# A change to a kernel

A Trainium2 kernel in raw Bass. Each change is traced through the code before it is run; then its result is given, and at the end why.

## The inputs

From the reference program:

~~~python
D_MODEL = 1024
BATCH = 1
SEQ = 256
DEPTH = 1
N_FOX_HEADS = 8
FOX_HEAD_DIM = 64
FOX_WIDTH = N_FOX_HEADS * FOX_HEAD_DIM
N_DIFF_HEADS = 4
DIFF_QK_DIM = 64
DIFF_V_DIM = 2 * DIFF_QK_DIM
DIFF_QK_WIDTH = N_DIFF_HEADS * 2 * DIFF_QK_DIM
DIFF_WIDTH = N_DIFF_HEADS * DIFF_V_DIM
MIX_WIDTH = FOX_WIDTH + DIFF_WIDTH
IN_SIZES = (FOX_WIDTH, FOX_WIDTH, FOX_WIDTH, N_FOX_HEADS,
            DIFF_QK_WIDTH, DIFF_QK_WIDTH, DIFF_WIDTH)
IN_WIDTH = sum(IN_SIZES)
IN_SPLITS = tuple(int(v) for v in np.cumsum(IN_SIZES)[:-1])
ROPE_THETA = 500000.0
ROPE_DIM = DIFF_QK_DIM // 4
D_FF = 2816
FFN_RESIDUAL_WEIGHT = 0.5
Q_BLOCK = 128
RMS_EPS = 1e-6
HG_HEADS = 8
HG_DK = 128
HG_DV = 128
HG_WIDTH = HG_HEADS * HG_DK
HG_CHUNK = 64
AT_HEADS = 8
AT_DH = 128
AT_WIDTH = AT_HEADS * AT_DH
MOBA_BLOCK = 256
MOBA_TOPK = 3
Q_CHUNK = 16
REL_BUCKETS = 32
REL_MAX_DIST = 128
D_FF_2 = -(-8 * D_MODEL // (3 * 256)) * 256
N_BRANCH = 2
NORM_EPS = 1e-6
IN_COLS = sum(IN_SIZES_2)
def setup_inputs(seed=0):
    out = dict(first_inputs(seed))
    for name, value in second_inputs(seed + 1).items():
        if name != "x":
            out[name + "_2"] = value
    return out
def setup_inputs(seed=0):
    import zlib
    import numpy as np
    out = dict(_drawn_inputs(seed))
    spreads = {}
    factors = {'ffn1_post_g': 3.858,
     'mix_post_g': 3.547,
     'fox_forget_b': 8.0,
     'diff_lambda_q1': 8.0,
     'diff_subln_g': 4.626,
     'ffn2_pre_g': 5.476,
     'ffn2_post_g': 7.928,
     'attn_norm_g_2': 5.625,
     'hg_out_norm_g_2': 8.0,
     'q_norm_g_2': 8.0,
     'k_norm_g_2': 8.0,
     'rel_bias_table_2': 5.003,
     'ffn_norm_g_2': 5.363}
    for name, (base, spread) in spreads.items():
        noise = np.random.default_rng([zlib.crc32(name.encode()), seed]).standard_normal(out[name].shape)
        drawn = base * np.exp(spread * noise) if base else spread * noise
        out[name] = __import__('jax').numpy.asarray(drawn.astype(out[name].dtype))
    for name, factor in factors.items():
        out[name] = (out[name] * factor).astype(out[name].dtype)
    return out
~~~

## The kernel

This version passes the check below. Parts that the changes do not touch are left out, as marked.

~~~python
from contextlib import ExitStack
import numpy as np
import concourse.bass as bass
from concourse import mybir
F32 = mybir.dt.float32
F32R = mybir.dt.float32r
BF16 = mybir.dt.bfloat16
U8 = mybir.dt.uint8
ALU = mybir.AluOpType
ACT = mybir.ActivationFunctionType
AX = mybir.AxisListType.X
P = 128
S = 256
TT = S // P
D = 1024
# ... lines 16 to 19 left out
BLK = 512
RING = 3
PIECE = 2048
# ... lines 23 to 31 left out
TOEP = 384
AUG = 64 + 2
FQ, FK, FV, DQ, DK, DV, MIX = 0, 8 * AUG, 16 * AUG, 16 * AUG + 512, 16 * AUG + 1024, 16 * AUG + 1536, 16 * AUG + 2048
HQ, HF, HI, HG, AQ, AK, AV, G0, G1 = (1024 * n for n in range(9))
PROJ = 9 * 1024
# ... lines 37 to 51 left out
FILLS = [DIFF_FIRST if u == T_WOUT else BY_HALF if u in (T_FFN1, T_WOUT2) else BY_TILE for u in range(9)]
C_ID, C_TRI, C_ONES, C_MASK, C_COS, C_SIN = 0, 128, 256, 384, 512, 528
C_END = 544
HG_FIRST, HG_LEAD, MOBA_FIRST = 24, 2, 54
MOBA_Q_SQUARES = [46, 47]
WIN_GROUPS = [1, 0]
DIFF_FROM, DIFF_LEAD, DIFF_BEHIND = 12, (4, 2), (5, 2, 2)
FOX_LEAD = (3, 3)
FOX_BEHIND = {4: (1, 2), 5: (1, 1), 6: (1, 1), 7: (1, 0)}
BY_B, BY_J = [(0, 0), (0, 1), (1, 0), (1, 1)], [(0, 0), (1, 0), (0, 1), (1, 1)]
LEVELS = [1, 2, 4, 8, 16, 32, 64]
R_LAM, R_FB, R_END = 0, 256, 264
G_TURN, G_QG, G_KG, G_GAM, G_END = 0, 72, 73, 74, 90
def constants():
    c = np.zeros((P, C_END), np.float32)
    row, col = np.arange(P)[:, None], np.arange(P)[None, :]
    c[:, C_ID:C_ID + P] = row == col
    c[:, C_TRI:C_TRI + P] = row <= col
    c[:, C_ONES:C_ONES + P] = 1.0
    c[:, C_MASK:C_MASK + P] = np.where(col > row, MASKED, 0.0)
    inv = np.float32(ROPE_THETA) ** (-np.arange(0, 16, 2, dtype=np.float32) / np.float32(16))
    ang = np.arange(S, dtype=np.float32)[:, None] * inv[None, :].astype(np.float32)
# ... lines 74 to 82 stand in the diff
    large = exact + (np.log(nf / exact) / np.log(REL_MAX_DIST / exact) * (REL_BUCKETS - exact)).astype(np.int32)
    bucket = np.where(dist < exact, dist, np.minimum(large, REL_BUCKETS - 1))
    hot = (np.arange(REL_BUCKETS)[:, None] == bucket[None, :]).astype(np.float32)
    return c, lv, hot
def per(ap, m):
    n = ap.shape[1]
    return ap.rearrange("p (k o) -> p k o", o=1).to_broadcast([ap.shape[0], n, m])
def build(nc, x_d, wg_d, wu_d, wd_d, win_d, wout_d, win2_d, whg_d, wat_d, wout2_d,
          fixed_d, rows_d, post_d, rel_d, level_d, hot_d, out_d, row_d, skew_d):
    with ExitStack() as ctx:
        def sb(name, shape, dt=F32):
            return ctx.enter_context(nc.sbuf_tensor(name, shape, dt))
        def sem(name):
            return ctx.enter_context(nc.semaphore(name))
        x = sb("x", [P, TT, D])
        raw = sb("raw", [P, RING, PIECE])
        whi = sb("whi", [P, RING, PIECE], F32R)
        wlo = sb("wlo", [P, RING, PIECE], F32R)
        act_hi = sb("act_hi", [P, KT, S], F32R)
        act_lo = sb("act_lo", [P, KT, S], F32R)
# ... lines 103 to 109 stand in the diff
        mask16 = sb("mask16", [P, P], BF16)
        xs = sb("xs", [P, TT, D])
        tmp = sb("tmp", [P, 2, BLK])
        junk = sb("junk", [P, D], BF16)
        post = sb("post", [P, D])
        with nc.sbuf_tensor("proj_rounded", [P, TT, PROJ], F32R) as proj_rounded:
            pass
        proj = sb("proj", [P, TT, PROJ])
        fgw = sb("fgw", [P, KT, 8])
        fgw_hi = sb("fgw_hi", [P, KT, 8], F32R)
        fgw_lo = sb("fgw_lo", [P, KT, 8], F32R)
        lf = sb("lf", [P, 5, TT, 8])
        lb = sb("lb", [P, 8, 8])
        lam = sb("lam", [P, 8])
        sums = sb("sums", [P, 62])
        post_ms = sb("post_ms", [P, TT])
        ms = sb("ms", [P, 32])
        rstd = sb("rstd", [P, 60])
        mhalf = sb("mhalf", [P, 32])
        warm = sb("warm", [P, 5])
        mx = sb("mx", [P, 8])
        nmx = sb("nmx", [P, 8])
        den = sb("den", [P, 4])
        rden = sb("rden", [P, 12])
# ... lines 134 to 140 stand in the diff
        e_sb = sb("att_e", [P, 2, 3 * P])
        pT_sb = sb("att_pT", [P, 2, 3 * P])
        dec_sb = sb("att_dec", [P, 2, 3 * P])
        qd_sb = dec_sb[:, :, :].rearrange("p a n -> p (a n)")[:, 0:2 * S].rearrange("p (a n) -> p a n", a=2)
        acc = ctx.enter_context(nc.psum_tensor("acc", [P, TT, 2, BLK], F32))
        gu = ctx.enter_context(nc.psum_tensor("gu", [P, TT, BLK], F32))
        tp = ctx.enter_context(nc.psum_tensor("tp", [P, 2, BLK], F32))
        def block_banks(g):
            b = g - 6
            if b < 6:
                return [gu, acc[:, 0, :, :], acc[:, 1, :, :], acc[:, 0, :, :], tp, acc[:, 0, :, :]][g] if b < 0 else \
# ... lines 152 to 157 stand in the diff
        tri = cst[:, C_TRI:C_TRI + P]
        ones = cst[:, C_ONES:C_ONES + P]
        x_in = [sem(f"x_in{i}") for i in range(2 * TT)]
        part_in = [sem(f"part_in{i}") for i in range(4)]
        part_hi, part_lo, warm_ready, fixed_in = sem("part_hi"), sem("part_lo"), sem("warm_ready"), sem("fixed_in")
        head_in, bias_parts_in, tail_in = sem("head_in"), sem("bias_parts_in"), sem("tail_in")
        raw_in = [sem(f"raw_in{s}") for s in range(RING)]
        hi_ready, lo_ready, piece_used = sem("hi_ready"), sem("lo_ready"), sem("piece_used")
        row_product, row_copied, row_padded = sem("row_product"), sem("row_copied"), sem("row_padded")
        row_out, rows_spread, bias_in, post_in = sem("row_out"), sem("rows_spread"), sem("bias_in"), sem("post_in")
        dve_setup, act_setup = sem("dve_setup"), sem("act_setup")
        src_ready, turn_full, turn_scaled = sem("src_ready"), sem("turn_full"), sem("turn_scaled")
        act_hi_ready, act_lo_ready = sem("act_hi_ready"), sem("act_lo_ready")
        row_sums, head_squares, head_sums = sem("row_sums"), sem("head_squares"), sem("head_sums")
        rstd_ready, pool_step, dve_step = sem("rstd_ready"), sem("pool_step"), sem("dve_step")
        post_gained = sem("post_gained")
        sil_ready, h_ready, hT_full = sem("sil_ready"), sem("h_ready"), sem("hT_full")
        hT_hi_ready, hT_lo_ready = sem("hT_hi_ready"), sem("hT_lo_ready")
        acc_bank, gu_first, x_half, post_mean = sem("acc_bank"), sem("gu_first"), sem("x_half"), sem("post_mean")
        evac_a, evac_d = sem("evac_a"), sem("evac_d")
        gate_rows, gate_copied = sem("gate_rows"), sem("gate_copied")
        gate_product, gate_abs, gate_log = sem("gate_product"), sem("gate_abs"), sem("gate_log")
# ... lines 180 to 189 left out
        hg_q, hg_k, hg_tot, hg_prod, hg_copied = (
            sem("hg_q"), sem("hg_k"), sem("hg_tot"), sem("hg_prod"), sem("hg_copied"))
# ... lines 192 to 215 left out
        turned = acc[:, 1, :, :]
# ... lines 217 to 228 left out
        def wout_banks(b):
            return (acc[:, 0, :, :], tp)[b]
        def total(m, t, b):
            return wout_banks(b)[:, t, :] if m == 1 else acc[:, t, b, :]
# ... lines 233 to 246 left out
        def win_place(b, t):
            if b < 3:
                return proj[:, t, DQ + b * BLK:DQ + (b + 1) * BLK]
            if b < 5:
                return heads(proj[:, t, (b - 3) * 8 * AUG:(b - 2) * 8 * AUG], 8)[:, :, 0:64]
            return proj[:, t, FV:FV + BLK]
        def fill_bank(u, i):
            if u == T_WOUT:
                return (gu if i < 2 else acc[:, 1, :, :])[:, i % 2, :]
            return {T_FFN2: acc[:, 1, :, :], T_WHG: acc[:, 1, :, :], T_WAT: gu, T_WOUT2: gu}.get(u, tp)[:, i % 2, :]
        def turned_place(u, t, h):
            if u in (T_WHG, T_WOUT2):
                return [heads(proj_rounded[:, t, col + h * BLK:col + (h + 1) * BLK], 4) for col in (HF, HG)]
# ... lines 260 to 267 left out
        for name in ("pre0", "post0", "pre1", "diff", "post1", "pre2", "post2", "pre3", "moba_q", "moba_k", "hg",
# ... lines 269 to 273 left out
            else:
                norms += [(name, t, 10 + 8 * t, 8, 1 / 128) if name == "hg" else
                          (name, t, t + (POST if name[:4] == "post" else 0), 1, 1 / D) for t in range(TT)]
        def norm_n(name, t=0):
            return [(m, a) for m, a, *_ in norms].index((name, t)) + 1
        def row_n(name, t, b=0):
            order = [("pre0", 0, 0), ("pre0", 1, 0)]
            for m in range(4):
                if m < 3:
                    order += [(f"post{m}", a, c) for a in range(TT) for c in range(2)]
# ... lines 284 to 296 left out
        def tot_of(n, t):
# ... lines 298 to 302 left out
            return post[:, t * 512 + at:t * 512 + at + (1024 >> n)]
        @block.sync
        def _(sp):
            def load(k, r, parts):
                if k >= RING:
                    sp.wait_ge(lo_ready, k - RING + 1 + 3 * r)
                for dst, src in parts:
                    sp.dma_start(dst, src).then_inc(raw_in[k % RING], 16)
            def gate_up(f, k, r, c, j):
                dst = raw[:, k % RING, :].rearrange("p (k n) -> p k n", k=4)
                load(k, r, [(dst[:, :, w * FC:(w + 1) * FC],
                             m.rearrange("(k p) n -> p k n", p=P)[:, 4 * j:4 * j + 4, bass.ds(c * FC, FC)])
                            for w, m in enumerate((wg_d[f], wu_d[f]))])
            def down(f, k, r, c):
                dst = raw[:, k % RING, :].rearrange("p (k n) -> p k n", k=2)
                load(k, r, [(dst[:, w, :], wd_d[f][bass.ds(c * FC + w * P, P), :]) for w in range(2)])
# ... lines 319 to 321 left out
            def half_piece(j, a):
                dst = raw[:, j, :].rearrange("p (k n) -> p k n", k=4)
                for w, m in enumerate((wg_d[0], wu_d[0])):
                    sp.dma_start(dst[:, 2 * a:2 * a + 2, w * FC:(w + 1) * FC],
# ... lines 326 to 352 left out
            def wide(w, k, r, col, j):
                dst = raw[:, k % RING, :].rearrange("p (k n) -> p k n", k=4)
                src = w.rearrange("(k p) n -> p k n", p=P)
                load(k, r, [(dst[:, 2 * a:2 * a + 2, :], src[:, 4 * j + 2 * a:4 * j + 2 * a + 2, bass.ds(col, BLK)])
# ... lines 357 to 364 left out
            def post_gain(m):
# ... lines 366 to 369 left out
                sp.dma_start(post[:, :], post_d[m:m + 1, :].to_broadcast([P, D])).then_inc(post_in, 16)
# ... lines 371 to 393 left out
        def _(pe):
# ... lines 395 to 424 left out
            def fill(u, i, src):
# ... lines 426 to 429 left out
                for a in range(4):
                    mm = pe.transpose(fill_bank(u, i)[:, a * P:(a + 1) * P], src(t, 4 * h + a), idn)
                mm.then_inc(turn_full, 1)
            def fills(u, src, *which):
                for i in which:
                    fill(u, i, src)
# ... lines 436 to 442 left out
            def warm_up(n):
                for _ in range(n):
                    pe.matmul(acc[:, 1, 1, :], junk[:, 0:P], junk[:, 0:BLK], start=True, stop=True)
# ... lines 446 to 502 left out
            def from_proj(col):
                return lambda t, k: proj[:, t, col + k * P:col + (k + 1) * P]
            def ffn(f, n0, u_next):
# ... lines 506 to 515 left out
                def down(k, r, hT, first, t):
# ... lines 517 to 519 left out
                    for a in range(2):
                        for b in range(2):
                            mm = three(acc[:, t, b, :], *hT(a, t), w_hi[:, a, b * BLK:(b + 1) * BLK],
# ... lines 523 to 525 left out
                def last_down(k, t):
# ... lines 527 to 529 left out
                    for b in range(2):
                        for a in range(2):
                            mm = three(acc[:, t, b, :], *of_last(a, t), w_hi[:, a, b * BLK:(b + 1) * BLK],
# ... lines 533 to 574 left out
            def turn_qk(p):
                kind, i = pair(p)
                for n in range(2):
                    for h in range(1 if kind == 1 else 2):
                        for t in range(TT):
                            if kind == 0:
                                src = proj[:, t, ((FQ, FK)[n] + (2 * i + h) * AUG):((FQ, FK)[n] + (2 * i + h + 1) * AUG)]
                            else:
                                col = (DQ, DK)[n] + i * P if kind == 1 else (AQ, AK)[n] + i * S + h * P
                                src = proj[:, t, col:col + P]
                            mm = pe.transpose(turned[0:src.shape[1], n, h * S + t * P:h * S + (t + 1) * P], src, idn)
# ... lines 586 to 614 left out
            def values(p):
# ... lines 616 to 618 left out
                for h in range(2):
                    wid = 64 if kind == 0 else P
                    col = (FV + i * P + 64 * h, DV + i * P, AV + i * S + h * P)[kind]
                    v = [proj[:, t, col:col + wid] for t in range(TT)]
# ... lines 623 to 676 left out
                        turn_qk(p + 2)
                    values(p)
                    products(FOX_BEHIND[p][1])
            def q_at(t, h):
                return proj[:, t, HQ + h * P:HQ + (h + 1) * P]
            def k_at(t, h):
                return proj[:, t, HF + h * P:HF + (h + 1) * P]
            def hg_turn(t):
                if t:
                    pe.wait_ge(hg_sig, t)
                    pe.wait_ge(hg_q0, t)
                for n, col in enumerate((HF, HQ)):
                    for h in range(8):
                        mm = pe.transpose(acc[:, n, h // 4, h % 4 * P:(h % 4 + 1) * P],
                                          proj[:, t, col + h * P:col + (h + 1) * P], idn)
                    mm.then_inc(hg_turned, 1)
            def hg_level(n, t):
                if n == 0:
                    pe.wait_ge(hg_q0, TT)
                    pe.wait_ge(hg_k, t + 1)
                else:
# ... lines 698 to 710 stand in the diff
                pe.wait_ge(hg_q, TT * n + 1)
                pe.wait_ge(hg_k, TT * n + 1)
                pe.wait_ge(hg_copied, TT * n + 1)
                for h in range(8):
                    mm = pe.matmul(acc[:, 0, h // 4, h % 4 * P:(h % 4 + 1) * P], k_at(0, h), q_at(1, h),
                                   start=True, stop=True)
                mm.then_inc(hg_prod, 1)
            def hg_values(t):
                pe.wait_ge(hg_copied, TT * len(LEVELS) + t + 1)
                pe.wait_ge(hg_cross, 1)
                for h in range(8):
# ... lines 722 to 729 stand in the diff
                block_half(n0, g0, h0)
                for p in range(p0, p0 + 4):
                    here = laid(p, 2 * h0)
                    scores(p)
                    quarters(n0, g0, here[0])
                    turn_weights(p)
                    quarters(n0, g0, here[1])
                    weights_read(p)
                    if p < p0 + 3:
                        turn_qk(p + 1)
                    values(p)
                    quarters(n0, g0, here[2])
            first_block()
            pe.wait_ge(bias_parts_in, 16 * 2)
            pe.matmul(acc[0:8, 0, 0, 0:S], rel[:, :], hot[:, :], start=True, stop=True).then_inc(row_product, 1)
            ffn(0, N_FFN1, T_WIN)
            start_block(T_WIN, N_WIN, block_banks(0))
            pe.wait_ge(dve_setup, 1)
            for f in range(KT):
                hi, lo = act_hi[:, f, :], act_lo[:, f, :]
                pe.matmul(tp[0:8, 0, 0:S], fgw_hi[:, f, :], hi, start=f == 0, stop=False)
# ... lines 751 to 801 left out
            for n in range(len(LEVELS) + 1):
# ... lines 803 to 823 left out
            for t in range(TT):
                if t:
                    filled(T_WHG, 4)
                for j in range(2):
                    half(N_WHG + j, 0, acc[:, :, 0, :], j, t, T_WHG)
            for j in range(2):
                for t in range(TT):
                    half(N_WHG + 2 + j, 0, acc[:, :, 1, :], j, t, T_WHG)
# ... lines 832 to 850 left out
            for b in range(2):
                for t in range(TT):
                    half(N_WOUT2 + b, 0, acc[:, :, b, :], 0, t, T_WOUT2)
# ... lines 854 to 857 left out
            for b in range(2):
                half(N_WOUT2 + 2 + b, 0, acc[:, :, b, :], 1, 0, T_WOUT2).then_inc(acc_bank, 1)
            half(N_WOUT2 + 2, 0, acc[:, :, 0, :], 1, 1, T_WOUT2)
            half(N_WOUT2 + 3, 0, acc[:, :, 1, :], 1, 1, T_WOUT2, tiles=[0])
            turn_x_half(T_FFN3, 0)
            half(N_WOUT2 + 3, 0, acc[:, :, 1, :], 1, 1, T_WOUT2, tiles=[1])
            turn_x_half(T_FFN3, 1)
            half(N_WOUT2 + 3, 0, acc[:, :, 1, :], 1, 1, T_WOUT2, tiles=[2, 3])
# ... lines 866 to 868 left out
        def _(act):
            def hi(k, r=0):
# ... lines 871 to 875 left out
                act.activation(split_weights(k)[0], raw[:, k % RING, :], ACT.Copy).then_inc(hi_ready, 1)
            def fills(u, *which):
                if u in TURN_AFTER:
                    act.wait_ge(piece_used, TURN_AFTER[u])
                for i in which:
                    f = turn_n(u) + i
                    act.wait_ge(turn_scaled, f + 1)
                    act.activation(turned_place(u, *FILLS[u][i])[0], heads(tmp[:, f % 2, :], 4), ACT.Copy)\
# ... lines 884 to 893 left out
            def acc_sums(m, t, b):
                await_bank(act, m, t, b)
                act.wait_ge(row_sums, row_n(f"post{m}", t, b) - 1)
# ... lines 897 to 919 left out
            def ffn(f, n0, n1):
# ... lines 921 to 935 left out
                def hidden(k, r, c):
# ... lines 937 to 939 left out
                    act.activation(hT_hi[:, :, :], tp[:, 0, :].rearrange("p (a n) -> p a n", a=2), ACT.Copy)\
# ... lines 941 to 970 left out
                for t in range(TT):
                    act.wait_ge(hT_full, h1 + NC + t)
                    act.activation(last_hT(act_hi, t), heads(tp[:, t, :], 2)[:, :, t * P:(t + 1) * P], ACT.Copy)\
                       .then_inc(hT_hi_ready, 1)
            def evac(g, used, dst):
                act.wait_ge(piece_used, used)
                src = block_banks(g)[:, 0, :]
                act.activation(dst, heads(src, 8) if len(dst.shape) == 3 else src, ACT.Copy, scale=rstd[:, 0:1])\
# ... lines 979 to 990 left out
            def q_out(p):
                kind = pair(p)[0]
                act.wait_ge(qkT_full, p + 1)
                if kind == 1:
                    act.activation(qd_sb[0:64, 0, :], turned[0:64, 0, 0:S], ACT.Copy, scale=FOX_SCALE)
                    act.activation(qd_sb[64:P, 1, :], turned[64:P, 0, 0:S], ACT.Copy, scale=FOX_SCALE).then_inc(qT_ready, 1)
                else:
                    r = AUG if kind == 0 else P
                    act.activation(q_sb[0:r, :, :], heads(turned[0:r, 0, :], 2), ACT.Copy,
                                   scale=FOX_SCALE if kind == 0 else cols[:, G_QG:G_QG + 1]).then_inc(qT_ready, 1)
            def exps(p):
# ... lines 1002 to 1005 left out
                src = logits(p)
                for h in range(2):
                    lt = late(p)[:, h * S:(h + 1) * S] if p < 8 else src[:, h, 0:S]
                    el = early(p)[:, h * P:(h + 1) * P] if p < 8 else src[:, h, S:3 * P]
# ... lines 1010 to 1014 left out
            def weights_out(p):
# ... lines 1016 to 1018 left out
                act.activation(pT_sb[:, 0, :], turned[:, 0, 0:3 * P], ACT.Copy).then_inc(pT_a, 1)
            def diff_and_fox():
                def squares(i):
                    act.wait_ge(o_out, i + 1)
                    for t in range(TT):
                        src = proj[:, t, MIX + BLK + i * P:MIX + BLK + (i + 1) * P]
                        n = 2 * i + t
                        ins = act.activation(junk[:, n * P:(n + 1) * P], src, ACT.Square, accum_out=sums[:, 2 + n:3 + n])
                    ins.then_inc(head_sums, 1)
# ... lines 1028 to 1090 left out
            def first_hi(j, a, n):
                cut = slice(a * BLK, (a + n) * BLK)
                act.wait_ge(part_in[2 * j + a // 2], 32)
                act.activation(split_weights(j)[0][:, cut], raw[:, j, cut], ACT.Copy)\
                   .then_inc(hi_ready if a + n == 4 else part_hi, 1)
            def first_setup():
                act.wait_ge(row_product, 1)
                act.activation(proj[0:8, 0, 0:S], acc[0:8, 0, 0, 0:S], ACT.Copy).then_inc(row_copied, 1)
# ... lines 1099 to 1101 left out
                act.wait_ge(tail_in, 16 * 3)
                act.activation(fgw_hi[:, :, :], fgw[:, :, :], ACT.Copy).then_inc(act_setup, 1)
# ... lines 1104 to 1119 left out
            act.dma_start(skew_d.rearrange("(p h n) -> p h n", p=P, h=8),
                          row_d.rearrange("(o h) n -> o h n", o=1).to_broadcast([P, 8, TOEP])).then_inc(rows_spread, 16)
# ... lines 1122 to 1151 left out
            for t in range(TT):
                z, q = (acc[:, n, :, :].rearrange("p b n -> p (b n)") for n in range(2))
                act.wait_ge(hg_turned, 2 * t + 1)
                act.activation(xs[:, t, :], z, ACT.Sigmoid)
                act.activation(proj[:, t, HF:HF + D], z, ACT.Sigmoid, scale=-1.0).then_inc(hg_sig, 1)
                act.wait_ge(hg_turned, 2 * t + 2)
                act.activation(proj[:, t, HQ:HQ + D], q, ACT.Copy, scale=HG_SCALE).then_inc(hg_q0, 1)
                after(N_WIN2, 6, HG_FIRST + 1 + 4 * t)
                if t == 0:
                    after(N_WIN2, 6, HG_FIRST + 3)
            after(N_WIN2, 6, HG_FIRST + 7)
            h = HG_FIRST + 8
            n = TT * (len(LEVELS) + 1)
            for _ in range(n):
                after(N_WIN2, 6, h)
                if h in MOBA_Q_SQUARES:
                    t = MOBA_Q_SQUARES.index(h)
                    act.wait_ge(hg_k, 2 * TT)
                    act.wait_ge(hg_tot, 2 * TT)
                    act.wait_ge(evac_a, 16)
                    act.wait_ge(evac_d, 16)
                    act.activation(xs[:, t, :], proj[:, t, AQ:AQ + D], ACT.Square).then_inc(head_squares, 1)
                h += 1
# ... lines 1175 to 1181 stand in the diff
                act.activation(xs[:, t, :], proj[:, t, AK:AK + D], ACT.Square).then_inc(head_squares, 1)
            after(N_WIN2, 6, h)
            for t in range(TT):
                act.wait_ge(hg_o, t + 1)
                act.wait_ge(head_sums, head_n("moba_k", t))
                act.activation(xs[:, t, :], acc[:, t, :, :].rearrange("p b n -> p (b n)"), ACT.Square)\
                   .then_inc(head_squares, 1)
                after(N_WIN2, 6, h + 1 + t)
            for t in range(TT):
                after(N_WIN2, 6, h + 3 + t)
                act.activation(proj[:, t, HF:HF + D], proj[:, t, HG:HG + D], ACT.Sigmoid).then_inc(hg_gate, 1)
            load_table(2, ACT.Exp)
            for h in range(h + 5, MOBA_FIRST - 1):
                after(N_WIN2, 6, h)
            left = attention_between(8, N_WIN2, 6, MOBA_FIRST)
            for h in left:
                next_hi(N_WIN2, 6, h)
            fills(T_WHG, 0, 1)
            fills(T_WHG, 2, 3)
            after(N_WIN2, 6, 71)
            act.wait_ge(evac_d, 24)
# ... lines 1203 to 1221 left out
        def _(pool):
            steps = [0]
            def link(ins):
                steps[0] += 1
                ins.then_inc(pool_step, 1)
                pool.wait_ge(pool_step, steps[0])
            def norm(name, tile=None):
                for m, t, col, n, inv in norms:
                    if m != name or tile not in (None, t):
                        continue
                    if name[:2] == "po":
                        pool.wait_ge(post_mean, TT * int(name[4:]) + t + 1)
                        pool.tensor_tensor(rstd[:, col:col + 1], post_ms[:, t:t + 1], mhalf[:, 0:1], ALU.pow)\
                            .then_inc(rstd_ready, 1)
                        continue
                    if name[:2] == "pr":
                        pool.wait_ge(row_sums, row_n(name, t))
                    else:
                        pool.wait_ge(head_sums, head_n(name, t))
                    link(pool.tensor_scalar(ms[:, 0:n], sums[:, col:col + n], inv, EPS, ALU.mult, ALU.add))
                    pool.tensor_tensor(rstd[:, col:col + n], ms[:, 0:n], mhalf[:, 0:n], ALU.pow).then_inc(rstd_ready, 1)
                    pool.wait_ge(rstd_ready, norm_n(name, t))
            def norms_between(m):
                if m < 3:
                    norm(f"post{m}")
                norm(f"pre{m + 1}")
            link(pool.memset(mhalf[:, :], -0.5))
            pool.wait_ge(part_in[3], 32)
            for dst, src in ((hot[:, :], hot_d), (rel[:, :], rel_d)):
                pool.dma_start(dst, src).then_inc(bias_parts_in, 16)
            with nc.allow_non_contiguous_dma(reason="eight columns"):
# ... lines 1253 to 1259 stand in the diff
            pool.wait_ge(evac_d, 2)
            for t in range(TT):
                qk = proj[:, t, DQ:DQ + D].rearrange("p (g n) -> p g n", g=16)
                x1, x2 = qk[:, :, 0:8], qk[:, :, 8:16]
                c, s = (cst[:, C + 8 * t:C + 8 * t + 8].rearrange("p (o n) -> p o n", o=1).to_broadcast([P, 16, 8])
                        for C in (C_COS, C_SIN))
                part = [xs[:, 0, BLK + n * P:BLK + (n + 1) * P].rearrange("p (g n) -> p g n", g=16) for n in range(4)]
                pool.tensor_tensor(part[0], x1, c, ALU.mult)
                pool.tensor_tensor(part[1], x2, s, ALU.mult)
                pool.tensor_tensor(part[2], x2, c, ALU.mult)
                link(pool.tensor_tensor(part[3], x1, s, ALU.mult))
                pool.tensor_tensor(x1, part[0], part[1], ALU.subtract)
                link(pool.tensor_tensor(x2, part[2], part[3], ALU.add))
            pool.nop().then_inc(roped, 1)
            norm("diff")
            norms_between(1)
            norms_between(2)
            for n in range(2, len(LEVELS) + 2):
                m = 2 ** (n - 2)
                for t in range(TT if n <= len(LEVELS) else 1):
                    pool.wait_ge(hg_tot, TT * (n - 2) + t + 1)
                    pool.wait_ge(hg_prod, TT * (n - 1) + t + 1)
                    k = proj[:, t, HF:HF + D].rearrange("p (b two m) -> p b two m", two=2, m=m)[:, :, 0, :]
                    tot = tot_of(n - 2, t).rearrange("p (b two) -> p b two", two=2)[:, :, 1:2]
                    pool.tensor_tensor(k, k, tot.to_broadcast([P, D // (2 * m), m]), ALU.mult).then_inc(hg_k, 1)
            norm("moba_q")
            norm("moba_k")
            for t in range(TT):
                v = heads(proj[:, t, AK:AK + D], 8)
                ins = pool.tensor_tensor(v, v, per(rstd[:, 42 + 8 * t:50 + 8 * t], P), ALU.mult)
            ins.then_inc(moba_normed, 1)
            pool.wait_ge(hg_o, TT)
            pool.wait_ge(rows_spread, 16)
            for t in range(TT):
                pool.dma_start(heads(proj[:, t, HI:HI + D], 8),
# ... lines 1295 to 1299 left out
        def _(dve):
            steps = [0]
            def link(ins):
                steps[0] += 1
                ins.then_inc(dve_step, 1)
# ... lines 1305 to 1309 left out
            def half_lo(k, b):
                dve.wait_ge(hi_ready, k + 1)
                w_hi, w_lo = (w[:, b * PIECE // 2:(b + 1) * PIECE // 2] for w in split_weights(k))
                ins = dve.tensor_tensor(w_lo, raw[:, k % RING, b * PIECE // 2:(b + 1) * PIECE // 2], w_hi.bitcast(F32),
                                        ALU.subtract)
                if b:
                    ins.then_inc(lo_ready, 1)
            def fill_scaled(u, i):
# ... lines 1318 to 1322 left out
                dve.tensor_tensor(heads(tmp[:, f % 2, :], 4), heads(fill_bank(u, i), 4),
                                  per(cols[:, at:at + 4], P), ALU.mult).then_inc(turn_scaled, 1)
            def fill_rest(u, i):
# ... lines 1326 to 1328 left out
                dve.tensor_tensor(rest, heads(tmp[:, f % 2, :], 4), hi.bitcast(F32), ALU.subtract)\
# ... lines 1330 to 1342 left out
            def gained(m, t, b):
                if t == 0 and b == 0:
                    dve.wait_ge(post_in, 16 * (m + 1))
                dve.wait_ge(row_sums, row_n(f"post{m}", t, b))
                dve.scalar_tensor_tensor(out=columns(xs, t, b), in0=total(m, t, b), scalar=32.0 if m == 1 else 16.0,
                                         in1=post[:, b * BLK:(b + 1) * BLK], op0=ALU.mult, op1=ALU.mult)\
                   .then_inc(post_gained, 1)
            def mean(m, t):
                at = POST + 2 * t
                dve.wait_ge(row_sums, row_n(f"post{m}", t, 1))
                dve.scalar_tensor_tensor(out=post_ms[:, t:t + 1], in0=sums[:, at:at + 1], scalar=EPS * D,
                                         in1=sums[:, at + 1:at + 2], op0=ALU.add, op1=ALU.add).then_inc(post_mean, 1)
            def postnorm(m, t):
                mean(m, t)
                gained(m, t, 1)
                dve.wait_ge(rstd_ready, norm_n(f"post{m}", t))
# ... lines 1359 to 1363 left out
            def residual(j, t, b):
                await_bank(dve, j, t, b)
                dve.tensor_tensor(columns(x, t, b), columns(x, t, b), acc[:, t, b, :], ALU.add).then_inc(x_half, 1)
# ... lines 1367 to 1387 left out
            def ffn(f, n0, n1):
# ... lines 1389 to 1420 left out
                for t in range(TT):
                    dve.wait_ge(hT_hi_ready, h1 + NC + t)
                    dve.tensor_tensor(last_hT(act_lo, t), heads(tp[:, t, :], 2)[:, :, t * P:(t + 1) * P],
                                      last_hT(act_hi, t).bitcast(F32), ALU.subtract).then_inc(hT_lo_ready, 1)
            def evac(g, used, dst):
                dve.wait_ge(piece_used, used)
                src = block_banks(g)[:, 1, :]
                dve.tensor_scalar(dst, heads(src, 8) if len(dst.shape) == 3 else src, rstd[:, 1:2], None, ALU.mult)\
# ... lines 1429 to 1441 left out
            def k_out(p):
# ... lines 1443 to 1446 left out
                elif kind == 0:
                    dve.tensor_copy(k_sb[0:AUG, :, :], heads(turned[0:AUG, 1, :], 2)).then_inc(kT_ready, 1)
                else:
                    dve.tensor_scalar(k_sb[:, :, :], heads(turned[:, 1, :], 2), cols[:, G_KG:G_KG + 1], None, ALU.mult)\
                       .then_inc(kT_ready, 1)
            def late_maxima(p):
                dve.wait_ge(scores_done, p + 1)
                n = 4 * (p % 2)
                dve.tensor_reduce(mx[:, n:n + 2], heads(late(p), 2), AX, ALU.max)
            def maxima(p, late_found=False):
                dve.wait_ge(scores_done, p + 1)
                lt, el = heads(late(p), 2), heads(early(p), 2)
                if p >= 8:
                    if p >= 10:
                        dve.wait_ge(exp_done, p - 1)
                    i, dst = p - 8, logits(p)
                    b = [heads(proj[:, t, HI + i * S:HI + (i + 1) * S], 2) for t in range(TT)]
                    for t in range(TT):
                        dve.scalar_tensor_tensor(out=dst[:, :, t * P:(t + 1) * P], in0=lt[:, :, t * P:(t + 1) * P],
                                                 scalar=MOBA_SCALE, in1=b[t], op0=ALU.mult, op1=ALU.add)
                    dve.scalar_tensor_tensor(out=dst[:, :, S:3 * P], in0=el, scalar=MOBA_SCALE, in1=b[1],
                                             op0=ALU.mult, op1=ALU.add).then_inc(logits_ready, 1)
                    dve.wait_ge(logits_ready, i + 1)
                    lt, el = dst[:, :, 0:S], dst[:, :, S:3 * P]
# ... lines 1471 to 1490 left out
            def output(p):
# ... lines 1492 to 1495 left out
                if kind == 1:
                    dve.wait_ge(lam_scaled, i + 1)
                    for t in range(TT):
                        r = n + 4 + (0 if t else 1)
                        ins = dve.tensor_scalar(tmp[:, 0, t * P:(t + 1) * P], o[1][t], rden[:, r:r + 1], None, ALU.mult)
                    ins.then_inc(other_scaled, 1)
                    dve.wait_ge(other_scaled, i + 1)
                for t in range(TT):
                    for h in range(1 if kind == 1 else 2):
                        r = rden[:, n + (0 if t else 2) + h:n + (0 if t else 2) + h + 1]
                        col = (MIX + i * P + 64 * h, MIX + BLK + i * P, AQ + i * S + h * P)[kind]
                        if kind == 1:
                            ins = dve.scalar_tensor_tensor(out=proj[:, t, col:col + P], in0=o[0][t], scalar=r,
                                                           in1=tmp[:, 0, t * P:(t + 1) * P], op0=ALU.mult, op1=ALU.subtract)
                        else:
                            wid = 64 if kind == 0 else P
                            ins = dve.tensor_scalar(proj[:, t, col:col + wid], o[h][t], r, None, ALU.mult)
                ins.then_inc(o_out, 1)
            def diff_and_fox():
                def normed(i):
                    dve.wait_ge(rstd_ready, norm_n("diff", i))
                    for t in range(TT):
                        d = proj[:, t, MIX + BLK + i * P:MIX + BLK + (i + 1) * P]
                        ins = dve.tensor_scalar(d, d, rstd[:, 2 + 2 * i + t:3 + 2 * i + t], None, ALU.mult)
                        if i == 3:
                            ins.then_inc(src_ready, 1)
# ... lines 1522 to 1590 left out
                        block_out(n0, g0, h)
                    if p < p0 + 3:
                        k_out(p + 1)
                    output(p)
                    if p < p0 + 3 and put_off:
                        next_lo(n0, g0, put_off.pop(0))
                    for h in here[2]:
                        block_out(n0, g0, h)
                        put_off.append(h)
                also(p0 + 3)
                return put_off
            def first_lo(j, a, n):
                cut = slice(a * BLK, (a + n) * BLK)
                if a + n == 4:
                    dve.wait_ge(hi_ready, j + 1)
                else:
                    dve.wait_ge(part_hi, a + 1 if j == 0 else 4)
                w_hi, w_lo = split_weights(j)
                dve.tensor_tensor(w_lo[:, cut], raw[:, j, cut], w_hi[:, cut].bitcast(F32), ALU.subtract)\
                   .then_inc(lo_ready if a + n == 4 else part_lo, 1)
            def first_setup():
                dve.wait_ge(tail_in, 16 * 3)
# ... lines 1613 to 1619 stand in the diff
                g = cols[:, G_TURN + 8 * T_WOUT + 4:G_TURN + 8 * T_WOUT + 8]
                link(dve.tensor_scalar(g, g, 1.0 - LAM_INIT, None, ALU.mult))
            dve.memset(junk[:, 0:BLK], 0.0).then_inc(warm_ready, 1)
            dve.memset(proj[0:8, 0, S:TOEP], MASKED).then_inc(row_padded, 1)
            dve.wait_ge(head_in, 16)
            fill_scaled(T_FFN1, 0)
            first_lo(0, 0, 1)
            fill_rest(T_FFN1, 0)
            first_lo(0, 1, 1)
            fill_scaled(T_FFN1, 1)
            first_lo(0, 2, 1)
            first_lo(0, 3, 1)
            fill_rest(T_FFN1, 1)
            fill_scaled(T_FFN1, 2)
            first_lo(1, 0, 2)
            fill_rest(T_FFN1, 2)
            fill_scaled(T_FFN1, 3)
            first_lo(1, 2, 2)
            fill_rest(T_FFN1, 3)
            lo(2)
            ffn(0, N_FFN1, N_WIN)
            norms_between(0, T_WIN, N_WIN)
# ... lines 1642 to 1651 left out
            for n in range(2):
                q1, k1 = (rows[:, R_LAM + (2 * n + a) * 64:R_LAM + (2 * n + a + 1) * 64] for a in range(2))
                ins = dve.tensor_tensor_reduce(tmp[:, 0, n * 64:(n + 1) * 64], q1, k1, 1.0, 0.0, ALU.mult, ALU.add,
                                               lam[:, n:n + 1])
            ins.then_inc(lam_in, 1)
            dve.wait_ge(gate_product, 1)
            for t in range(TT):
                ins = dve.scalar_tensor_tensor(out=lf[:, 0, t, :], in0=tp[:, 0, 8 * t:8 * t + 8], scalar=rstd[:, t:t + 1],
                                               in1=rows[:, R_FB:R_FB + 8], op0=ALU.mult, op1=ALU.add)
            link(ins)
# ... lines 1662 to 1699 left out
            for t in range(TT):
                dve.wait_ge(hg_sig, t + 1)
                f, k = heads(xs[:, t, :], 8), heads(proj[:, t, HF:HF + D], 8)
# ... lines 1703 to 1707 left out
                after(N_WIN2, 6, HG_FIRST + 1 + 4 * t)
                if t == 0:
                    after(N_WIN2, 6, HG_FIRST + 3)
            after(N_WIN2, 6, HG_FIRST + 7)
            h = HG_FIRST + 8
            def decay_q(n, t):
                dve.wait_ge(hg_prod, TT * (n - 1) + t + 1)
                q = proj[:, t, HQ:HQ + D]
                if n == 1:
                    dve.wait_ge(hg_q0, TT)
                    dve.tensor_tensor(q, q, xs[:, t, :], ALU.mult).then_inc(hg_q, 1)
                    return
                m = 2 ** (n - 2)
                right = q.rearrange("p (b two m) -> p b two m", two=2, m=m)[:, :, 1, :]
                tot = tot_of(n - 2, t).rearrange("p (b two) -> p b two", two=2)
                dve.wait_ge(hg_q, TT * (n - 2) + t + 1)
                dve.tensor_tensor(right, right, tot[:, :, 0:1].to_broadcast([P, D // (2 * m), m]), ALU.mult)\
                   .then_inc(hg_q, 1)
                if n <= len(LEVELS):
                    nxt = tot_of(n - 1, t).rearrange("p (b o) -> p b o", o=1)
                    dve.tensor_tensor(nxt, tot[:, :, 0:1], tot[:, :, 1:2], ALU.mult).then_inc(hg_tot, 1)
# ... lines 1729 to 1742 stand in the diff
                at = {"moba_q": 26, "moba_k": 42, "hg": 10}[name] + 8 * t
                dve.tensor_reduce(sums[:, at:at + 8], heads(xs[:, t, :], 8), AX, ALU.add).then_inc(head_sums, 1)
            for n in range(len(LEVELS) + 1):
                for t in range(TT):
                    if n < len(LEVELS) or t:
                        decay_q(n + 1, t)
                    diag(n, t)
                    after(N_WIN2, 6, h)
                    if h in MOBA_Q_SQUARES:
                        square_sums("moba_q", MOBA_Q_SQUARES.index(h))
                    h += 1
            for t in range(TT):
                square_sums("moba_k", t)
            after(N_WIN2, 6, h)
            for t in range(TT):
                dve.wait_ge(rstd_ready, norm_n("moba_q", t))
                v = heads(proj[:, t, AQ:AQ + D], 8)
                ins = dve.tensor_tensor(v, v, per(rstd[:, 26 + 8 * t:34 + 8 * t], P), ALU.mult)
                if t:
                    ins.then_inc(moba_normed, 1)
                square_sums("hg", t)
                after(N_WIN2, 6, h + 1 + t)
            for t in range(TT):
                dve.wait_ge(rstd_ready, norm_n("hg", t))
                dve.tensor_tensor(heads(proj[:, t, HQ:HQ + D], 8), heads(acc[:, t, :, :].rearrange("p b n -> p (b n)"), 8),
# ... lines 1768 to 1787 left out
            def merge_hg(b):
                dve.wait_ge(piece_used, N_WHG + 2 + 2 * b)
                dve.wait_ge(merge_gates, TT)
                for t in range(TT):
                    total, gate = (proj[:, t, col + b * BLK:col + (b + 1) * BLK] for col in (HI, G0))
                    dve.tensor_tensor(total, acc[:, t, b, :], gate, ALU.mult).then_inc(merged, 1)
# ... lines 1794 to 1821 left out
def kernel(**inputs):
    import concourse.bacc as bacc
    from concourse.bass_utils import run_bass_kernel_spmd
    def of(name, *shape):
        return np.ascontiguousarray(np.asarray(inputs[name]).reshape(shape))
    const, lv, hot_np = constants()
    one = np.ones((P, 8), np.float32)
    def by_feature(name):
        return of(name, KT, P).T
    def of_head(name, times):
        return np.repeat(of(name, P, 1), times, axis=1)
    packed_cols = np.concatenate([
# ... lines 1834 to 1838 left out
    packed_rows = np.concatenate([
# ... lines 1840 to 1853 left out
    arrays["fixed"] = np.concatenate([packed_cols, const], axis=1)
    arrays["packed_rows"] = np.ascontiguousarray(packed_rows)
    arrays["post_gains"] = np.concatenate([of(n, 1, D) for n in ("ffn1_post_g", "mix_post_g", "ffn2_post_g")], axis=0)
    arrays["rel_table"] = of("rel_bias_table_2", REL_BUCKETS, 8)
    arrays["level_masks"] = lv.reshape(P, -1)
# ... lines 1859 to 1863 left out
    row = nc.dram_tensor("bias_rows", (8, TOEP), F32, kind="Internal").ap()
    build(nc, d["x"], [d[f"gate{f}"] for f in range(3)], [d[f"up{f}"] for f in range(3)],
          [d[f"down{f}"] for f in range(3)], d["w_in"], d["w_out"], d["w_in_2"], d["w_branch_hg_2"],
          d["w_branch_attn_2"], d["w_out_2"], d["fixed"], d["packed_rows"], d["post_gains"], d["rel_table"],
          d["level_masks"], d["one_hot"], out, row, skew)
    r = run_bass_kernel_spmd(nc, [{"in_" + n: a for n, a in arrays.items()}], core_ids=[0])
    return r.results[0]["out"].reshape(1, S, D)
~~~

## The check

Each version is built for the chip and then run in the instruction-level simulator with its race detector on. The run must end, and the outputs must be finite and agree with the reference within bounds. A version can fail by a data race, a semaphore race, a deadlock, NaN or inf, wrong values, a read of memory that it has not written, or a refusal by the build. The simulator fills memory that was never written with NaN and refuses most reads of bytes that still belong to an earlier tile.

## Change 1, to the kernel above

~~~diff
--- before.py
+++ after.py
@@ -74,9 +74,10 @@
     for t in range(TT):
         c[:, C_COS + 8 * t:C_COS + 8 * t + 8] = np.cos(ang[t * P:(t + 1) * P])
         c[:, C_SIN + 8 * t:C_SIN + 8 * t + 8] = np.sin(ang[t * P:(t + 1) * P])
-    lv = np.zeros((P, len(LEVELS), P), np.float32)
+    lv = np.zeros((P, len(LEVELS), P // 2), np.float32)
     for n, m in enumerate(LEVELS):
-        lv[:, n, :] = (row // (2 * m) == col // (2 * m)) & (row // m % 2 == 0) & (col // m % 2 == 1)
+        right = np.arange(P)[np.arange(P) // m % 2 == 1][None, :]
+        lv[:, n, :] = (row // (2 * m) == right // (2 * m)) & (row // m % 2 == 0)
     dist = 255 - np.arange(S)
     exact = REL_BUCKETS // 2
     nf = np.maximum(dist, 1).astype(np.float32)
@@ -103,7 +104,7 @@
         rows = sb("rows", [P, R_END])
         fixed = sb("fixed", [P, C_END + G_END])
         cols, cst = fixed[:, 0:G_END], fixed[:, G_END:G_END + C_END]
-        level = sb("level", [P, len(LEVELS), P], U8)
+        level = sb("level", [P, len(LEVELS), P // 2], U8)
         hot = sb("hot", [REL_BUCKETS, S])
         rel = sb("rel", [REL_BUCKETS, 8])
         id16 = sb("id16", [P, P], BF16)
@@ -134,7 +135,7 @@
         with ExitStack() as ffn_part:
             sil, hid = (ffn_part.enter_context(nc.sbuf_tensor(n, [P, TT, FC], F32)) for n in ("sil", "hid"))
             hT_hi, hT_lo = (ffn_part.enter_context(nc.sbuf_tensor(n, [P, 2, S], F32R)) for n in ("hT_hi", "hT_lo"))
-        with nc.sbuf_tensor("hg_attn", [P, 8, 3, P], F32) as attnT:
+        with nc.sbuf_tensor("hg_attn", [P, 3, 8, P], F32) as attnT:
             pass
         q_sb = sb("att_q", [P, 2, S])
         k_sb = sb("att_k", [P, 2, S])
@@ -152,6 +153,8 @@
                     [gu, acc[:, 0, :, :], acc[:, 1, :, :]][b % 3]
             return [gu, tp][b % 2] if b < 14 else [acc[:, 0, :, :], tp][b % 2]
         FORMER = {3: 1, 5: 3, 9: 6, 10: 7, 11: 8, 12: 9, 14: 12, 15: 13, 16: 14, 17: 15, 18: 16, 19: 17, 21: 19, 22: 20, 23: 21}
+        def right_of(ap, m):
+            return ap.rearrange("p (b two m) -> p b two m", two=2, m=m)[:, :, 1, :]
         def heads(ap, n):
             return ap.rearrange("p (h n) -> p h n", h=n)
         idn = cst[:, C_ID:C_ID + P]
@@ -698,13 +701,16 @@
                     pe.wait_ge(hg_q, TT * (n - 1) + t + 1)
                     if n > 1:
                         pe.wait_ge(hg_k, TT * (n - 1) + t + 1)
-                    pe.wait_ge(hg_copied, TT * (n - 1) + t + 1)
+                    pe.wait_ge(hg_copied, TT * max(n - 2, 0) + t + 1)
                 for h in range(8):
-                    out = acc[:, t, h // 4, h % 4 * P:(h % 4 + 1) * P]
-                    if n == len(LEVELS):
-                        mm = pe.matmul(out[0:64, 64:P], k_at(t, h)[:, 0:64], q_at(t, h)[:, 64:P], start=True, stop=True)
+                    if n == 0:
+                        mm = pe.matmul(acc[:, t, h // 4, h % 4 * P:(h % 4 + 1) * P], k_at(t, h), q_at(t, h),
+                                       start=True, stop=True)
                     else:
-                        mm = pe.matmul(out, k_at(t, h), q_at(t, h), start=True, stop=True)
+                        m = LEVELS[n - 1]
+                        keys = 64 if m == 64 else P
+                        out = acc[0:keys, t, n % 2, h * 64:(h + 1) * 64].rearrange("p (b m) -> p b m", m=m)
+                        mm = pe.matmul(out, k_at(t, h)[:, 0:keys], right_of(q_at(t, h), m), start=True, stop=True)
                 mm.then_inc(hg_prod, 1)
             def hg_across():
                 n = len(LEVELS)
@@ -722,8 +728,8 @@
                     v = [proj[:, a, HI + h * P:HI + (h + 1) * P] for a in range(TT)]
                     o = acc[:, t, h // 4, h % 4 * P:(h % 4 + 1) * P]
                     if t:
-                        pe.matmul(o, attnT[:, h, 1, :], v[0], start=True, stop=False)
-                    mm = pe.matmul(o, attnT[:, h, 2 if t else 0, :], v[t], start=not t, stop=True)
+                        pe.matmul(o, attnT[:, 1, h, :], v[0], start=True, stop=False)
+                    mm = pe.matmul(o, attnT[:, 2 if t else 0, h, :], v[t], start=not t, stop=True)
                 mm.then_inc(hg_o, 1)
             def attention_between(p0, n0, g0, h0):
                 turn_qk(p0)
@@ -1175,7 +1181,7 @@
             act.wait_ge(evac_a, 18)
             act.wait_ge(evac_d, 18)
             act.wait_ge(hg_prod, n + 1)
-            act.activation(attnT[:, :, 1, :], heads(acc[:, 0, :, :].rearrange("p b n -> p (b n)"), 8), ACT.Copy)\
+            act.activation(attnT[:, 1, :, :], heads(acc[:, 0, :, :].rearrange("p b n -> p (b n)"), 8), ACT.Copy)\
                .then_inc(hg_cross, 1)
             for t in range(TT):
                 act.wait_ge(head_sums, head_n("moba_q", t))
@@ -1253,7 +1259,7 @@
                 pool.dma_start(fgw[:, :, :], win_d.rearrange("(k p) n -> p k n", p=P)[:, :, FOX_GATE:FOX_GATE + 8])\
                     .then_inc(tail_in, 16)
             pool.dma_start(rows[:, :], rows_d.to_broadcast([P, R_END])).then_inc(tail_in, 16)
-            pool.dma_start(post[:, 0:len(LEVELS) * P], level_d).then_inc(tail_in, 16)
+            pool.dma_start(post[:, 0:len(LEVELS) * P // 2], level_d).then_inc(tail_in, 16)
             norm("pre0")
             norms_between(0)
             pool.wait_ge(evac_a, 2)
@@ -1613,7 +1619,7 @@
                 dve.wait_ge(fixed_in, 16)
                 dve.tensor_copy(id16[:, :], idn)
                 dve.tensor_copy(mask16[:, :], cst[:, C_MASK:C_MASK + P])
-                dve.tensor_copy(level[:, :, :].rearrange("p l n -> p (l n)"), post[:, 0:len(LEVELS) * P])
+                dve.tensor_copy(level[:, :, :].rearrange("p l n -> p (l n)"), post[:, 0:len(LEVELS) * P // 2])
                 dve.wait_ge(act_setup, 1)
                 dve.tensor_tensor(fgw_lo[:, :, :], fgw[:, :, :], fgw_hi[:, :, :].bitcast(F32), ALU.subtract)\
                    .then_inc(dve_setup, 1)
@@ -1729,14 +1735,18 @@
                     dve.wait_ge(hg_tot, TT * (n - 1) + t + 1)
             def diag(n, t):
                 dve.wait_ge(hg_prod, TT * n + t + 1)
-                src = heads(acc[:, t, :, :].rearrange("p b n -> p (b n)"), 8)
-                dst = attnT[:, :, 2 * t, :]
+                src = heads(acc[:, t, :, :].rearrange("p b n -> p (b n)"), 8) if n == 0 else \
+                    heads(acc[:, t, n % 2, :], 8)
+                dst = attnT[:, 2 * t, :, :]
                 if n == 0:
                     ins = dve.tensor_tensor(dst, src, idn.rearrange("p (o n) -> p o n", o=1).to_broadcast([P, 8, P]), ALU.mult)
                 elif n == len(LEVELS):
-                    ins = dve.tensor_copy(dst[0:64, :, 64:P], src[0:64, :, 64:P])
+                    ins = dve.tensor_copy(dst[0:64, :, 64:P], src[0:64, :, :])
                 else:
-                    ins = dve.copy_predicated(dst, level[:, n - 1:n, :].to_broadcast([P, 8, P]), src)
+                    m = LEVELS[n - 1]
+                    to = right_of(dst.rearrange("p h n -> p (h n)"), m)
+                    mask = level[:, n - 1:n, :].to_broadcast([P, 8, 64])
+                    ins = dve.copy_predicated(to, mask, src)
                 ins.then_inc(hg_copied, 1)
             def square_sums(name, t):
                 dve.wait_ge(head_squares, head_n(name, t) - head_n("diff", 3))
~~~

### Trace

**1. The diff, hunk by hunk.**
- `constants`: `lv` becomes [128, 7, 64], one column per query in a right half.
- `level`: [P, 7, 64] U8.
- `hg_attn`: [P, 8, 3, P] becomes [P, 3, 8, P], the same 12288 bytes per partition.
- `right_of`: a new view helper.
- `hg_level`: the `hg_copied` wait changes from level n-1 to `max(n - 2, 0)`. For n >= 1 the product is 64 columns wide, in bank `n % 2` of `acc[:, t]`.
- `hg_values` and ACT's cross copy: the new index order of `attnT`.
- Pool DMA and DVE copy of the masks: 448 columns of `post` instead of 896.
- `diag`: new source, destination and mask views.

**2. Host mask.** For m=2, `right` is 2,3,6,7,...,126,127, which is 64 entries for every m. `right_of` walks b first and then m: block 0 gives 2,3 and block 1 gives 6,7, the same order. The predicate keeps rows in the same 2m block with an even half. The old column test `col // m % 2 == 1` is now true by construction. The array `lv.reshape(P, -1)` is [128, 448] and the DMA destination is `post[:, 0:448]`. The declaration of the DRAM arrays is left out. The copy target `level` flattened is also 7·64 = 448, so all three sizes agree.

**3. Matmul shapes.** At n=1, m=1, `right_of(q_at(t, h), 1)` is [128, 64, 1] and `out` is [128, 64] viewed as [128, 64, 1]. At n=4, m=8, both are [128, 8, 8]. At n=7, m=64, keys=64: lhsT is [128, 64], rhs is [128, 1, 64], and out is [64, 1, 64] at partition 0. Head 7 ends at column 512, so one level fills exactly one 2 KiB bank of fp32 and no output crosses a bank. Every matmul starts its own group and nothing accumulates, so `start=True` clearing the bank's bits costs no earlier head its data; the Trainium skill's PSUM page says that only bits are cleared.

**4. Does PE overwrite a bank that DVE still reads?** `diag(n, t)` makes `hg_copied` 2n+t+1.
- n=1 writes bank 1 and waits for t+1, which is `diag(0, t)`, the reader of both banks.
- n=2 writes bank 0 and waits for t+1. Its last reader was `diag(0, t)`.
- n=3 writes bank 1 and waits for 2+t+1, which is `diag(1, t)`.
- n=7 writes bank 1 and waits for 10+t+1, which is `diag(5, t)`.

While DVE reads bank n%2, PE may write bank (n+1)%2, a separate bank, so there is no collision. `hg_across` writes both banks of `acc[:, 0]` after `hg_copied` 15, which is `diag(7, 0)`. DVE issues `diag(6, 0)` earlier in its FIFO, so bank 0 is free too.

**5. Did the dropped wait protect q or k?** `decay_q(n, t)` waits for `hg_prod` 2(n-1)+t+1, so PE has finished reading q at level n-1. PE at level n waits for `hg_q` 2(n-1)+t+1, the matching increment. Pool's k update for n=2 waits for `hg_prod` 3 or 4, and PE at n=2 waits for `hg_k` 3 or 4. Both operands keep their own handshakes. The last q decay gives `hg_q` 15, the last k update gives `hg_k` 15, and `hg_across` waits for both.

**6. Did the dropped wait order one `diag` after the previous one?** Formerly `diag(n+1, t)` followed `diag(n, t)` through PE. The VectorE page warns that queue order alone does not make a same-engine read of fresh bytes safe, and `copy_predicated` preserves old destination values. For `diag(0, t)` to `diag(1, t)`, PE's n=1 wait still needs `hg_copied` t+1. After that, each `decay_q` from n=2 to 7 ends with `dve.wait_ge(hg_tot, TT * (n - 1) + t + 1)`, its own increment if the left-out setup leaves 2. Before `diag(3, 0)`, `decay_q(4, 0)` and `decay_q(3, 1)` were issued after `diag(2, 0)` and awaited. One pair stays without such a wait: `diag(6, 1)` to `diag(7, 1)`, since `decay_q(8, 1)` makes no total and PE's n=7 wait is 12. They overlap on partitions 0 to 63, columns 96 to 127.

**7. That pair, followed.** `diag(7, 1)` is a `tensor_copy` that only writes these bytes. Level 6 has m=32 and its mask is false there: row//64 is 0 and column//64 is 1. It changes nothing there, and a read-back would precede the later write in the FIFO. `diag(7, 0)`, a reduction and `decay_q(8, 1)` also lie between them. This is write after write on one strict FIFO and not a read of fresh data.

**8. Destination of `diag`.** `attnT[:, 2 * t, :, :]` is contiguous, 1024 values, so "p (h n)" is a legal merge; the old interleaved layout would not have allowed it. For m=4 `to` is [128, 128, 4], 512 elements. Blocks of 2m divide 128, so no block crosses a head. Source and mask are [128, 8, 64], 512 elements in the same order: head, block, position. Element j of head h lands in column right[j]. At n=7, `dst[0:64, :, 64:P]` and `src[0:64, :, :]` are both [64, 8, 64].

**9. Does `copy_predicated` accept unequal dimensions?** For n=1 to 6 `to` is [128, 512/m, m] while mask and data are [128, 8, 64]. Each is at most three dimensions and the counts are equal, which a streaming engine can process. The Trainium skill does not say whether the dimension sizes must match, and the builder's check is not printed. This remains a real uncertainty, but no printed line shows a refusal. Data comes from one PSUM input with a fp32 SBUF output and a U8 SBUF mask, as before.

**10. Consumers and aliasing.** ACT waits for `hg_prod` 17, which is 16 levels plus `hg_across`, and writes slot 1. `hg_values` reads slot 1 and slot 0 or 2, after `hg_copied` 15+t and `hg_cross`. Slots 0, 1 and 2 have their writers. Bytes shared with `att_q` and the later tiles span the same 12 KiB; the MoBA writers wait for `qkT_full`, which PE raises. The exact place of the first MoBA transposes after `hg_values` is left out. `diag(0, t)` fills all 128 columns of its slots first, so no NaN survives under a false mask.

**11. Weighing.** No wait was tightened, so no cycle appears, and space shrinks. The riskiest data access is PE writing level n+1 during `diag(n, t)`; `acc[0:keys, t, n % 2, ...]` with `TT * max(n - 2, 0) + t + 1` closes it. The main remaining risk is a builder or simulator check on the unequal shapes in `copy_predicated`, then strictness about the pair of step 7. The forecast is a pass.

Verdict before the run: it passes the check (chance of passing: 77 in 100).

### Result

The version failed with a data race.

~~~text
RaceCondition: Single-core race (core 0)
WRITE(hg_attn) without proper synchronization with prior op WRITE(hg_attn) which is DVE instruction #435, but this WRITE is only synchronized with DVE instructions through #434.
Prior Instruction I-6026 : DVE CopyPredicated wait:S[hg_prod]>=14 out=[dt.float32@hg_attn_set+2080:[[3072, 128], [64, 16], [1, 32]]] in=[dt.uint8@level_set+320:[[448, 128], [0, 8], [1, 64]], dt.float32@acc_set+1024:[[2048, 128], [1, 512]]]  update:S[hg_copied]++1
Current Instruction I-6037 : DVE TensorCopy wait:S[hg_prod]>=16 out=[dt.float32@hg_attn_set+2112:[[3072, 64], [128, 8], [1, 64]]] in=[dt.float32@acc_set+1536:[[2048, 64], [1, 512]]]  update:S[hg_copied]++1
~~~

## Trying a fix

The message sets `diag(6, 1)`, I-6026, which raises `hg_copied` to 14, against `diag(7, 1)`, I-6037. Both write slot 2 of `hg_attn` on partitions 0 to 63, columns 96 to 127 of each head. Step 7 names the pair but wrongly lets DVE queue order stand for a completion. `diag(7, 1)` waits for `hg_prod` 16, and PE's n=7 product now waits only for `hg_copied` 12 through `max(n - 2, 0)`; formerly it waited for 14. `decay_q(8, 1)` makes no total, so no `hg_tot` wait helps. A false mask does not remove the write. The repair must make the final copy wait for its predecessor's completion. DVE is the place: restoring PE's wait would undo the two-bank overlap. Earlier levels have the `hg_tot` waits.

~~~diff
--- before.py
+++ after.py
@@ -1742,4 +1742,5 @@
                     ins = dve.tensor_tensor(dst, src, idn.rearrange("p (o n) -> p o n", o=1).to_broadcast([P, 8, P]), ALU.mult)
                 elif n == len(LEVELS):
+                    dve.wait_ge(hg_copied, TT * n + t)
                     ins = dve.tensor_copy(dst[0:64, :, 64:P], src[0:64, :, :])
                 else:
~~~

`diag(7, 0)` now waits for `hg_copied` 14 and `diag(7, 1)` for 15, so `diag(6, 1)` has completed before either copy starts. All counted increments come from earlier DVE instructions, and no later one can be outstanding, so neither a cycle nor a semaphore race arises. No space changes. A later race or wrong values from the unequal `copy_predicated` shapes could still show, but the operand order agrees, so a pass is likely. Chance of passing: 88 in 100.

The patched version passed the check.

The run confirms that the race is gone and bounds hold; the patched version was not run on a chip. The wait is a real completion order, but exceeds the need: 14 at `diag(7, 1)` should do, while 15 adds `diag(7, 0)` in another slot. `diag(7, 0)` needs no new wait, because the `hg_tot` wait of `decay_q(7, 1)` follows `diag(6, 0)`. That these `hg_tot` waits count their own increments rests on left-out setup lines; the passing run reports no race there. Restoring PE's wait for 14 at n=7, t=1 alone should also do, and would give up the overlap only there; it was not run.

## Why change 1 failed

Queue order on DVE does not order two writes for this check; that deciding rule comes from the message. In the passing kernel PE waited for TT·6 + 2 = 14 before its n=7 product for t=1, and `hg_prod` carried that order to DVE. The skill pages call VectorE strict FIFO. With `diag(7, 0)` and `decay_q(8, 1)` in between, and a false mask on the shared elements, chip harm is unlikely; not run on a chip.

The trace in hindsight. Step 6 found the exact pair and saw that no wait of its own orders it. Step 7 then dismissed it with "This is write after write on one strict FIFO and not a read of fresh data." That assumed the race detector accepts engine order for writes or looks at mask values, and neither was checked.

The printed code hinted otherwise: DVE waits on its own increments at `dve.wait_ge(hg_q, TT * (n - 2) + t + 1)`, and its `link` raises `dve_step` as Pool's `link` raises the count it then waits for (the rest of DVE's is left out). The old PE wait of TT·(n-1)+t+1 also ordered each `diag` behind the one before it in the same slot.

Step 11 repeated the error by ranking this pair below a supposed shape check on `copy_predicated`. The message prints that instruction with output `[64, 16], [1, 32]` beside mask `[0, 8], [1, 64]`, and the patched version passed with those shapes unchanged, so the build and simulator take them. The bank and operand counts of steps 4 and 5 hold.

To carry over. When a cross-engine wait is loosened so that a producer may run one level ahead, list each pair of accesses by one engine such as DVE to the same bytes, at least one of them a write, that it also ordered, and find another completion wait or an explicit drain for each pair, the last trip included. This detector compares the access patterns' bytes and does not accept DVE queue order between two overlapping writes.
